# A change to a kernel

A Trainium2 kernel in raw Bass. Each change is traced through the code before it is run; then its result is given, and at the end why.

## The inputs

From the reference program:

~~~python
D_MODEL = 1024
BATCH = 1
SEQ = 256
DEPTH = 1
MLA_HEADS = 16
MLA_Q_RANK = 256
MLA_KV_RANK = 256
MLA_NOPE_DIM = 64
MLA_ROPE_DIM = 32
MLA_QK_DIM = MLA_NOPE_DIM + MLA_ROPE_DIM
MLA_V_DIM = D_MODEL // MLA_HEADS
ROPE_THETA = 10000.0
DIFF_HEADS = 8
DIFF_QK_DIM = 64
DIFF_V_DIM = D_MODEL // DIFF_HEADS
N_EXPERTS = 16
CAPACITY_FACTOR = 2
EXPERT_FF = 2 * D_MODEL
Q_BLOCK = 128
EPS = 1e-6
IN_COLS = (
    MLA_Q_RANK,
    MLA_KV_RANK,
    MLA_ROPE_DIM,
    DIFF_HEADS * 2 * DIFF_QK_DIM,
    DIFF_HEADS * 2 * DIFF_QK_DIM,
    DIFF_HEADS * DIFF_V_DIM,
    D_MODEL,
    D_MODEL,
)
IN_WIDTH = sum(IN_COLS)
HEAD_DIM = 64
CONV_HEADS = 4
ATTN_HEADS = 8
SGU_HEADS = 4
CONV_W = CONV_HEADS * HEAD_DIM
ATTN_W = ATTN_HEADS * HEAD_DIM
SGU_W = SGU_HEADS * HEAD_DIM
D_MIX = CONV_W + ATTN_W + SGU_W
D_IN_PROJ = 3 * CONV_W + 3 * ATTN_W + 2 * SGU_W
CONV_WIDTH = 3
CHUNK = 128
D_FF = 4 * D_MODEL
PLE_DIM = 256
_drawn_inputs = setup_inputs
def setup_inputs(seed=0):
    out = dict(first_inputs(seed))
    for name, value in second_inputs(seed + 1).items():
        if name != "x":
            out[name + "_2"] = value
    return out
def setup_inputs(seed=0):
    import zlib
    import numpy as np
    out = dict(_drawn_inputs(seed))
    spreads = {}
    factors = {'b_gate': 6.916,
     'mla_q_norm_w': 8.0,
     'mla_kv_norm_w': 8.0,
     'mla_q_hnorm_w': 8.0,
     'mla_k_hnorm_w': 8.0,
     'diff_q_hnorm_w': 3.999,
     'diff_k_hnorm_w': 4.744,
     'diff_lambda': 4.988,
     'diff_subln_w': 4.263,
     'ffn_norm_w': 3.595,
     'q_norm_g_2': 112.314,
     'k_norm_g_2': 200.0,
     'sgu_norm_g_2': 42.639,
     'sgu_b_2': 32.473,
     'norm3_g_2': 200.0,
     'norm2_g_2': 6.393,
     'p_2': 4.335,
     'w_ple_gate_2': 6.155,
     'w_ple_proj_2': 4.344}
    for name, (base, spread) in spreads.items():
        noise = np.random.default_rng([zlib.crc32(name.encode()), seed]).standard_normal(out[name].shape)
        drawn = base * np.exp(spread * noise) if base else spread * noise
        out[name] = __import__('jax').numpy.asarray(drawn.astype(out[name].dtype))
    for name, factor in factors.items():
        out[name] = (out[name] * factor).astype(out[name].dtype)
    return out
~~~

## The kernel

This version passes the check below. Parts that the changes do not touch are left out, as marked.

~~~python
from contextlib import ExitStack
import math
import concourse.bass as bass
import concourse.mybir as mybir
F32 = mybir.dt.float32
F32R = mybir.dt.float32r
I32 = mybir.dt.int32
ALU = mybir.AluOpType
ACT = mybir.ActivationFunctionType
AX = mybir.AxisListType.X
P = 128
T = 256
HALVES = T // P
# ... lines 14 to 24 left out
EXPERTS, CAP, FF = 16, 32, 2048
# ... lines 26 to 33 left out
OWN_SLOTS, SLOT = 8, 2048
# ... lines 35 to 42 left out
DENSE_SLOTS = 5
WBUFS = OWN_SLOTS - DENSE_SLOTS
DMA_SCRATCH = 1024
SBUF_BASE = DMA_SCRATCH + 128
# ... lines 47 to 65 left out
RSQRT_MAGIC = float(0x5F3759DF)
def hybrid_blocks(nc, t):
    ctx = ExitStack()
    with ctx:
        used = [SBUF_BASE]
        def sb(name, shape, dt=F32):
            v = nc.alloc_sbuf_tensor_at(name, shape, dt, offset=used[0]).ap()
            used[0] += (math.prod(shape[1:]) * 4 + 31) // 32 * 32
            return v
        def sem(name):
            return ctx.enter_context(nc.semaphore(name))
        spare_slot = sb("spare_slot", [P, WIDE])
        ring_at = used[0]
        ring = sb("ring", [P, OWN_SLOTS, SLOT])
        w_split = nc.alloc_sbuf_tensor_at("w_split", [P, WBUFS, 2, SLOT // 2], F32R,
                                          offset=ring_at + DENSE_SLOTS * SLOT * 4).ap()
        xs = sb("xs", [P, HALVES, D])
        xn = sb("xn", [P, HALVES, D])
        hT_at = used[0]
        hT_hi, hT_lo = sb("hT_hi", [P, KT, T], F32R), sb("hT_lo", [P, KT, T], F32R)
        hT_f = nc.alloc_sbuf_tensor_at("hT_f", [P, KT, T], F32, offset=hT_at).ap()
        hT_slot = nc.alloc_sbuf_tensor_at("hT_slot", [P, WIDE], F32, offset=hT_at).ap()
        ident = sb("ident", [P, P])
        ones = sb("ones", [P, P])
# ... lines 90 to 98 stand in the diff
        stat = sb("stat", [P, 640])
        arena_at = used[0]
        arena = sb("arena", [P, 25 * 1024])
        ps = ctx.enter_context(nc.psum_tensor("ps", [P, 8, 512], F32))
        psf = ps[:, :, :].rearrange("p b n -> p (b n)")
        def at(off, *shape):
            n = math.prod(shape)
            v = arena[:, off:off + n]
            names = "abcd"[:len(shape)]
            if len(shape) > 1:
                v = v.rearrange(f"p ({' '.join(names)}) -> p {' '.join(names)}", **dict(zip(names, shape)))
            return v
        def split_at(name, off, *shape):
            return nc.alloc_sbuf_tensor_at(name, [P, *shape], F32R, offset=arena_at + off * 4).ap()
        K = 1024
# ... lines 114 to 122 left out
        cT = [split_at(n, 18 * K + 1152 + i * K, 2, RT, T) for i, n in enumerate(("cT_hi", "cT_lo"))]
# ... lines 124 to 131 left out
        kr = at(24 * K + 832, HALVES, ROPE)
        posb = at(14 * K, 4, T)
        posi = at(15 * K, 3, T).bitcast(I32)
        EXPERT_RING = 2 * K
        hid_g = at(22 * K, FCOL)
        hid = at(22 * K + 512, FCOL)
        hidT = at(23 * K, 4, P)
        xe = at(23 * K + 512, KT, CAP)
        gated = at(23 * K + 768, HALVES, P)
        scat = at(24 * K, T)
        ye = at(24 * K + 256, DCOL)
        onehot = at(24 * K + 512, HALVES, CAP)
# ... lines 144 to 150 stand in the diff
        sgu_in = at(0, SG, P)
        p_in = at(512, HALVES, PLE)
        wsT = at(0, SG, P)
        pT = [split_at(n, 512 + i * 512, PLE // P, T) for i, n in enumerate(("pT_hi", "pT_lo"))]
        p_f = at(1536, PLE // P, T)
        yT = [split_at(n, (18 + i * 2) * K, KT, T) for i, n in enumerate(("yT_hi", "yT_lo"))]
        a_bT = at(4 * K, 2, T)
        a_hT = at(4 * K + 512, 2, T)
        root_row = at(6 * K, T)
        diag = at(6 * K + 256, T)
        conv = at(5 * K, 2, T + CONVW - 1)
        conv_y = at(5 * K + 520, T)
# ... lines 163 to 175 left out
        fT = [split_at(n, i * 8 * K, DFF // P, T) for i, n in enumerate(("fT_hi", "fT_lo"))]
# ... lines 177 to 186 left out
        sums = [stat[:, 88 + 4 * i:92 + 4 * i] for i in range(2)]
        rec = [stat[:, 96 + 4 * i:100 + 4 * i] for i in range(2)]
        lam, lam_s = stat[:, 104:105], stat[:, 106:108]
        qk_w, qk_w2 = stat[:, 126:127], stat[:, 125:126]
        freq = stat[:, 108:124]
        posc_f = stat[:, 128:136]
        nw = [stat[:, 440 + 64 * i:504 + 64 * i] for i in range(3)]
        ss_kr = stat[:, 232:234]
        ss_d, rstd_d = stat[:, 16:48], stat[:, 48:80]
        ss_o, rstd_o = stat[:, 272:288], stat[:, 288:304]
        rmax, rsum, rinv = stat[:, 304:306], stat[:, 306:308], stat[:, 308:310]
        rstd_0 = stat[:, 310:312]
# ... lines 199 to 205 stand in the diff
        chunk_used, tail_loaded = sem("chunk_used"), sem("tail_loaded")
        split_hi, split_lo, tile_used = sem("split_hi"), sem("split_lo"), sem("tile_used")
        x_loaded, norm_w_loaded = sem("x_loaded"), sem("norm_w_loaded")
        vec_loaded, small_loaded = sem("vec_loaded"), sem("small_loaded")
        late_loaded, pw_raw = sem("late_loaded"), sem("pw_raw")
        gate_bias_loaded = sem("gate_bias_loaded")
        masks_ready = sem("masks_ready")
        vec_done, vec_ready = sem("vec_done"), sem("vec_ready")
        ffn_vec_ready = sem("ffn_vec_ready")
        pw_done, pw_ready = sem("pw_done"), sem("pw_ready")
        tr_done, hi_ready, lo_ready = sem("tr_done"), sem("hi_ready"), sem("lo_ready")
        sq_act, rstd_ready = sem("sq_act"), sem("rstd_ready")
        xn_dve, xn_act, x_ready = sem("xn_dve"), sem("xn_act"), sem("x_ready")
        block_dve, block_act = sem("block_dve"), sem("block_act")
        sq_ready, sq_read = sem("sq_ready"), sem("sq_read")
        c_sq, c_norm = sem("c_sq"), sem("c_norm")
        cT_done, cT_hi, cT_lo = sem("cT_done"), sem("cT_hi"), sem("cT_lo")
        dqk_ready, qk_ready = sem("dqk_ready"), sem("qk_ready")
        lam_in, lam_exp = sem("lam_in"), sem("lam_exp")
        angle_ready, trig_ready = sem("angle_ready"), sem("trig_ready")
        gate_in, gate_ready = sem("gate_in"), sem("gate_ready")
        hT_done, hT_evac, hS_done, hS_read = sem("hT_done"), sem("hT_evac"), sem("hS_done"), sem("hS_read")
        max_ready, exp_done, prob_ready = sem("max_ready"), sem("exp_done"), sem("prob_ready")
        hP_done, hP_evac, hO_done, hO_evac = sem("hP_done"), sem("hP_evac"), sem("hO_done"), sem("hO_evac")
# ... lines 230 to 236 stand in the diff
        xe_ready, silu_done, hid_ready = sem("xe_ready"), sem("silu_done"), sem("hid_ready")
        hidT_done, hidT_ready, ye_ready = sem("hidT_done"), sem("hidT_ready"), sem("ye_ready")
        gated_ready, scat_done, scat_ready = sem("gated_ready"), sem("scat_done"), sem("scat_ready")
        bank_scattered, e_scatter, moe_added = sem("bank_scattered"), sem("e_scatter"), sem("moe_added")
        diag_ready, row_done, row_read, conv_read = sem("diag_ready"), sem("row_done"), sem("row_read"), sem("conv_read")
        gelu_done, v_ready = sem("gelu_done"), sem("v_ready")
        qk2_ready, qkT2_done, qkT2_evac = sem("qk2_ready"), sem("qkT2_done"), sem("qkT2_evac")
        z_done, left_ready, taken_ready = sem("z_done"), sem("left_ready"), sem("taken_ready")
        stick_cleared, left_read, w_ready = sem("stick_cleared"), sem("left_read"), sem("w_ready")
        wT_done, wT_ready, qk_w2_ready = sem("wT_done"), sem("wT_ready"), sem("qk_w2_ready")
        yb_done, y_conv, y_pair, y_gate = sem("yb_done"), sem("y_conv"), sem("y_pair"), sem("y_gate")
# ... lines 248 to 252 left out
        dve_step, act_step, pool_step = sem("dve_step"), sem("act_step"), sem("pool_step")
# ... lines 254 to 299 left out
        def dense_freed(slot):
            r = RING_TURN[slot // 2]
            last = EXPERTS * EXPERT_CHUNKS - 1
            return T1_RELEASES + last - (turn(last) - r) % TURNING + 1
        ALL_EXPERTS = T1_RELEASES + EXPERTS * EXPERT_CHUNKS
# ... lines 305 to 308 left out
        SET = {"A": 0, "B": 4, "C": 1}
        def pieces(name):
            cols = COLS[name]
            n = -(-cols // 512)
            width = cols // n if cols % 512 and cols % 512 < 256 else 512
            return [(c, min(width, cols - c)) for c in range(0, cols, width)]
        def pset(s, h, n=D):
            return psf[:, 512 * SET[s] + h * D:512 * SET[s] + h * D + n]
        def cut_up(name):
            return pieces(name)[0][1] < 512 < COLS[name]
        def two_pieces(src):
            return src.rearrange("p (j c) -> p j c", j=2)[:, :, 0:C_COLS // 2]
# ... lines 321 to 327 stand in the diff
        CORNERS = [(j, h) for j in range(2) for h in range(HALVES)]
        block = ctx.enter_context(nc.Block())
        @block.sync
        def _(sp):
            x_dram = t["x"][0].rearrange("(h p) d -> p h d", p=P)
            sp.dma_start(xs[:, :, :], x_dram).then_inc(x_loaded, 16)
            def load(i):
                slot = i % DENSE_SLOTS
                if i >= n_first and i - DENSE_SLOTS < n_first:
                    sp.wait_ge(chunk_used, dense_freed(slot))
                elif i >= DENSE_SLOTS:
                    sp.wait_ge(split_lo, 2 * (i - DENSE_SLOTS + 1))
# ... lines 340 to 397 left out
            with sp.Fori(1, EXPERTS // PAIR) as pair_i:
# ... lines 399 to 403 left out
            for i, (j, h) in enumerate(CORNERS):
# ... lines 405 to 416 left out
            return EVACS.index(name) + 1
        def half_complete(engine, name, h):
            if h == 0:
                engine.wait_ge(half_done, HALVES_APART.index(name) + 1)
            else:
                engine.wait_ge(tile_used, done(name))
        def corner_complete(engine, name, i):
            if i < len(CORNERS) - 1:
                engine.wait_ge(corner_done, list(CLOSED).index(name) * (len(CORNERS) - 1) + i + 1)
            else:
                engine.wait_ge(tile_used, done(name))
        def corner(name, i):
# ... lines 429 to 434 stand in the diff
            def step(ins):
                count[0] += 1
                ins.then_inc(pool_step, 1)
                pool.wait_ge(pool_step, count[0])
            def mask(buf, fill_in, fill_out, op, pattern, mult):
                step(pool.memset(buf[:, :], fill_in))
                pool.affine_select(out=buf[:, :], in_=buf[:, :], compare_op=op, fill=fill_out, base=0,
                                   pattern=pattern, channel_multiplier=mult).then_inc(masks_ready, 1)
            mask(ident, 0.0, 1.0, ALU.not_equal, [[-1, P]], 1)
            step(pool.memset(raw_mask, 0.0))
            step(pool.affine_select(out=raw_mask, in_=raw_mask, compare_op=ALU.is_gt, fill=-2.0 ** 126, base=1 - P,
                                    pattern=[[1, P]], channel_multiplier=1))
            step(pool.tensor_scalar(never[:, :], raw_mask, 1.0, None, ALU.mult))
            pool.tensor_scalar(ident_r[:, :], ident[:, :], 1.0, None, ALU.mult).then_inc(masks_ready, 1)
            pool.memset(ones[:, :], 1.0).then_inc(masks_ready, 1)
            pool.iota(slot_ids[:, :], pattern=[[1, CAP]], base=1, channel_multiplier=0, allow_small_or_imprecise_dtypes=True).then_inc(masks_ready, 1)
            for i in range(HR):
                f = pool.memset(freq[:, i:i + 1], INV_FREQ[i])
            f.then_inc(masks_ready, 1)
# ... lines 454 to 459 stand in the diff
                pool.tensor_tensor(xn[:, h, :], dq[:, h, :], dq[:, h, :], ALU.mult).then_inc(od_sums, 1)
            pool.wait_ge(od_root, 1)
            for h in range(HALVES):
                od = dq[:, h, :].rearrange("p (n d) -> p n d", d=DV)
                r = rstd_o[:, h * DHEADS:(h + 1) * DHEADS]
                step(pool.tensor_tensor(od, od, r.unsqueeze(2).to_broadcast([P, DHEADS, DV]), ALU.mult))
                step(pool.tensor_tensor(od, od, wl.unsqueeze(1).to_broadcast([P, DHEADS, DV]), ALU.mult))
            pool.sem_inc(od_ready, 1)
            pool.wait_ge(gate_ready, 3)
            cols = slice(D // 2, D)
            pool.tensor_tensor(dq[:, :, cols], dq[:, :, cols], gb[:, :, cols], ALU.mult).then_inc(od_gated, 1)
            pool.wait_ge(hP_done, DHEADS + HEADS)
            step(pool.memset(router_w, 0.0))
            step(pool.tensor_tensor(router_w[:, :, 0:EXPERTS], router[:, :, :],
                                    vec[:, VEC["ffn_norm_w"]:VEC["ffn_norm_w"] + KT].unsqueeze(2).to_broadcast([P, KT, EXPERTS]),
                                    ALU.mult))
            step(pool.tensor_tensor(group_sum, ident[:, 0:EXPERTS], ident[:, CAP:CAP + EXPERTS], ALU.add))
            step(pool.tensor_tensor(group_sum, group_sum, ident[:, 2 * CAP:2 * CAP + EXPERTS], ALU.add))
            pool.tensor_tensor(group_sum, group_sum, ident[:, 3 * CAP:3 * CAP + EXPERTS], ALU.add).then_inc(router_w_ready, 1)
            pool.wait_ge(gather_done, 1)
            pool.wait_ge(pw_raw, 3)
            step(pool.affine_select(out=wsT, in_=wsT, compare_op=ALU.is_ge, fill=0.0, base=0, pattern=[[0, SG], [1, P]],
                                    channel_multiplier=-1))
# ... lines 483 to 485 left out
            pool.wait_ge(moe_added, 4 * EXPERTS + 4)
# ... lines 487 to 492 left out
        def _(act):
# ... lines 494 to 503 left out
            def square_half():
                act.activation(xn[:, 0, :], xs[:, 0, :], ACT.Square, accum_out=ss_x[:, 0:1]).then_inc(sq_act, 1)
# ... lines 506 to 508 left out
            def high_stage(s, base, weight, kts=range(KT)):
                for kt in kts:
# ... lines 511 to 513 left out
                    act.activation(hT_hi[:, kt, :], ps[:, base + kt // 2, (kt % 2) * T:(kt % 2 + 1) * T], ACT.Copy,
# ... lines 515 to 533 left out
            act.activation(xn[:, 1, :], xs[:, 1, :], ACT.Square, accum_out=ss_x[:, 1:2])
# ... lines 535 to 541 left out
            for j in range(2):
                for h in range(HALVES):
                    act.activation(sq[:, (2 * j + h) * RANK:(2 * j + h + 1) * RANK], c_sb[:, h, j * RANK:(j + 1) * RANK], ACT.Square,
                                   accum_out=ss_c[:, 2 * j + h:2 * j + h + 1]).then_inc(c_sq, 1)
            for h in range(HALVES):
                act.activation(sq[:, D + h * ROPE:D + (h + 1) * ROPE], c_sb[:, h, 2 * RANK:C_COLS], ACT.Square,
                               accum_out=ss_kr[:, h:h + 1]).then_inc(c_sq, 1)
# ... lines 549 to 609 left out
            for i in range(DHEADS + 1):
# ... lines 611 to 626 left out
                if i >= 1:
                    u = i - 1
                    act.wait_ge(max_ready, u + 1)
                    for j in range(4):
                        e = act.activation(diff_scores[u % 3][:, j, :], diff_scores[u % 3][:, j, :], ACT.Exp,
                                           bias=mxn[u % 2][:, j:j + 1], accum_out=sums[u % 2][:, j:j + 1])
# ... lines 633 to 638 left out
            for i in range(HEADS + 1):
# ... lines 640 to 650 left out
                if i >= 1:
# ... lines 652 to 654 left out
                    for h in range(HALVES):
                        e = act.activation(scores[u % 2][:, h, :], ps[:, 5, h * T:(h + 1) * T], ACT.Exp,
                                           bias=mxn[u % 2][:, h:h + 1], scale=QK ** -0.5, accum_out=sums[u % 2][:, h:h + 1])
# ... lines 658 to 674 left out
            for i, (j, h) in enumerate(CORNERS):
                cols = slice(j * 512, (j + 1) * 512)
                act.wait_ge(x_ready, i + 1)
                square = act.activation(xn[:, h, cols], xs[:, h, cols], ACT.Square, accum_out=ss_corner[:, h, j:j + 1])
# ... lines 679 to 686 left out
            for h in range(HALVES):
                e = act.activation(logit[:, h, :], ps[:, 4, h * EXPERTS:(h + 1) * EXPERTS], ACT.Exp, bias=rmax[:, h:h + 1],
# ... lines 689 to 696 left out
            with act.Fori(0, EXPERTS // PAIR) as pair_i:
# ... lines 698 to 822 left out
            for i, (j, h) in enumerate(CORNERS):
# ... lines 824 to 827 left out
        def _(dve):
            count = [0]
            def step(ins):
                count[0] += 1
                ins.then_inc(dve_step, 1)
                dve.wait_ge(dve_step, count[0])
            def roots(ss, out, n, dim, ready=None, between=None):
                v, a, y = nw[0][:, 0:n], nw[1][:, 0:n], nw[2][:, 0:n]
                step(dve.tensor_scalar(v, ss, 1.0 / dim, EPS, ALU.mult, ALU.add))
                step(dve.tensor_scalar(a.bitcast(I32), v.bitcast(I32), 1, None, ALU.logical_shift_right))
                step(dve.tensor_scalar(y.bitcast(I32), a.bitcast(I32), -1.0, RSQRT_MAGIC, ALU.mult, ALU.add))
                step(dve.tensor_scalar(v, v, -0.5, None, ALU.mult))
                for k in range(3):
                    step(dve.tensor_tensor(a, y, y, ALU.mult))
                    step(dve.tensor_tensor(a, a, v, ALU.mult))
                    last = dve.scalar_tensor_tensor(out if k == 2 else y, a, 1.5, y, ALU.add, ALU.mult)
# ... lines 844 to 848 left out
            def square_half():
                step(dve.scalar_tensor_tensor(xn[:, 1, :], xs[:, 1, :], 1.0, xs[:, 1, :], ALU.mult, ALU.mult,
                                              accum_out=ss_x[:, 1:2]))
# ... lines 852 to 867 left out
            def low_stage(s, base, weight, kts=range(KT)):
                for kt in kts:
                    if kt % 2 == 0:
                        dve.wait_ge(hi_ready, KT * STAGES.index(s) + kt + 2)
                    src = ps[:, base + kt // 2, (kt % 2) * T:(kt % 2 + 1) * T]
# ... lines 873 to 889 left out
            dve.wait_ge(vec_done, 1)
# ... lines 891 to 901 left out
            dve.wait_ge(vec_done, 2)
# ... lines 903 to 920 left out
            for i, (op, c) in enumerate(((ALU.arith_shift_right, 12), (ALU.bitwise_and, 4095))):
# ... lines 922 to 933 left out
            def distances(h):
# ... lines 935 to 937 left out
                step(dve.scalar_tensor_tensor(posb[:, 2, :], posb[:, 2, :], 4096.0, posb[:, 3, :], ALU.mult, ALU.add))
# ... lines 939 to 947 left out
            step(dve.tensor_scalar(turns, ang, 1.0 / (2 * math.pi), ROUND, ALU.mult, ALU.add))
            step(dve.tensor_scalar(turns, turns, -ROUND, None, ALU.add))
            for c in TWO_PI_PARTS:
                step(dve.scalar_tensor_tensor(ang, turns, -c, ang, ALU.mult, ALU.add))
            step(dve.tensor_scalar(sin_a, ang, PI_BELOW, -PI_BELOW, ALU.min, ALU.max))
            step(dve.tensor_scalar(ang, ang, math.pi / 2, None, ALU.add))
            step(dve.tensor_scalar(tmp, ang, math.pi, -2 * math.pi, ALU.is_gt, ALU.mult))
            step(dve.tensor_tensor(ang, ang, tmp, ALU.add))
# ... lines 956 to 963 left out
            dve.tensor_reduce(lam_s, lam_t, AX, ALU.add).then_inc(lam_in, 1)
            step(dve.tensor_tensor(rows("mla_q_hnorm_w")[:, 0:NOPE], rows("mla_q_hnorm_w")[:, 0:NOPE],
                                   rows("mla_k_hnorm_w")[:, 0:NOPE], ALU.mult))
            def head_sums(n, src, out):
                dve.wait_ge(sq_ready, n + 1)
                dve.tensor_reduce(out, src, AX, ALU.add).then_inc(sq_read, 1)
# ... lines 970 to 972 left out
            def diff_scale(buf):
                v = buf.rearrange("p h (n d) -> p (h n) d", d=DQK)
                dve.tensor_tensor(v, v, rstd_d.unsqueeze(2).to_broadcast([P, 2 * HEADS, DQK]), ALU.mult).then_inc(dqk_ready, 1)
            def rotate(x1, x2, cos, sin, t1, t2, third=None):
# ... lines 977 to 982 left out
                if third in (None, 2):
                    step(dve.tensor_tensor(x2, x2, cos, ALU.mult))
                    step(dve.tensor_tensor(x2, x2, t1, ALU.add))
            def rope(third):
                q4 = q.rearrange("p h (n d) -> p h n d", d=QK)
                full = [P, HALVES, HEADS, HR]
                rotate(q4[:, :, :, NOPE:NOPE + HR], q4[:, :, :, NOPE + HR:QK], cos_t.unsqueeze(2).to_broadcast(full),
                       sin_t.unsqueeze(2).to_broadcast(full), *rope_t, third=third)
# ... lines 991 to 1011 left out
            step(dve.tensor_scalar(lam, lam_s[:, 0:1], LAM_INIT, lam_s[:, 1:2], ALU.add, ALU.subtract))
            dve.wait_ge(trig_ready, 1)
            sin_t, cos_t = (trig[:, i, :].rearrange("p (h i) -> p h i", h=HALVES) for i in (4, 5))
            step(dve.tensor_tensor(kr, c_sb[:, :, 2 * RANK:C_COLS],
                                   rows("mla_k_hnorm_w")[:, NOPE:QK].unsqueeze(1).to_broadcast([P, HALVES, ROPE]), ALU.mult))
# ... lines 1017 to 1028 left out
            step(dve.tensor_tensor(ss_k.rearrange("p (h n) -> p h n", h=HALVES), ss_k.rearrange("p (h n) -> p h n", h=HALVES),
                                   ss_kr.unsqueeze(2).to_broadcast([P, HALVES, HEADS]), ALU.add))
# ... lines 1031 to 1042 left out
            step(dve.tensor_tensor(qh, qh, rstd_q.unsqueeze(2).to_broadcast([P, n_heads, QK]), ALU.mult))
            low_parts("dv", 5, 7)
            step(dve.tensor_tensor(qh, qh, rows("mla_q_hnorm_w").unsqueeze(1).to_broadcast([P, n_heads, QK]), ALU.mult))
# ... lines 1046 to 1048 left out
            def gate_bias(name, g, h):
                dve.wait_ge(tile_used, done(name))
                dve.scalar_tensor_tensor(g[:, h, :], pset(SETS[name], h), rstd_0[:, h:h + 1], bgate,
                                         ALU.mult, ALU.add).then_inc(gate_in, 1)
            for i in range(1, DHEADS + 2):
                if i - 1 < DHEADS:
# ... lines 1055 to 1059 left out
                    for m in range(2):
                        dve.scalar_tensor_tensor(s[:, 2 * m:2 * m + 2, :].rearrange("p h k -> p (h k)"),
                                                 dist.rearrange("p h k -> p (h k)"), -2.0 ** (-8.0 * (u + 1) / DHEADS),
                                                 ps[:, 5 + m, :], ALU.mult, ALU.add).then_inc(hS_read, 1)
# ... lines 1064 to 1085 left out
                if i == 5 or i == 6:
                    kh = kf[:, i - 5, :].rearrange("p (n d) -> p n d", d=QK)[:, :, 0:NOPE]
                    r = rstd_k[:, (i - 5) * HEADS:(i - 4) * HEADS]
                    dve.tensor_tensor(kh, kh, r.unsqueeze(2).to_broadcast([P, HEADS, NOPE]), ALU.mult).then_inc(qk_ready, 1)
                if i == 7:
                    wide = [P, HALVES, HEADS, ROPE]
                    dve.tensor_tensor(kf.rearrange("p h (n d) -> p h n d", d=QK)[:, :, :, NOPE:QK],
                                      kr.unsqueeze(2).to_broadcast(wide),
                                      rstd_k.rearrange("p (h n) -> p h n", h=HALVES).unsqueeze(3).to_broadcast(wide),
# ... lines 1095 to 1103 left out
            for i in range(1, HEADS + 3):
# ... lines 1105 to 1141 left out
                if i == 6:
                    dve.wait_ge(od_sums, HALVES)
                    step(dve.tensor_reduce(ss_o, sq.rearrange("p (n d) -> p n d", d=DV), AX, ALU.add))
                if i == 7:
                    roots(ss_o, rstd_o, 2 * DHEADS, DV, od_root)
            for i in range(2):
# ... lines 1148 to 1151 left out
                dve.tensor_tensor(ga[:, :, c], ga[:, :, c], dq[:, :, c], ALU.add).then_inc(merged_ready, 1)
            low_stage("merge", 0, None)
            low_parts("out", 3)
            def add_product(name):
                for h in range(HALVES):
                    half_complete(dve, name, h)
                    dve.tensor_tensor(xs[:, h, :], pset(SETS[name], h), xs[:, h, :], ALU.add).then_inc(x_ready, 1)
            def add_corner(name, i):
                j, h = CORNERS[i]
                x = xs[:, h, j * 512:(j + 1) * 512]
                corner_complete(dve, name, i)
                dve.tensor_tensor(x, corner(name, i), x, ALU.add).then_inc(x_ready, 1)
            for i in range(3):
                add_corner("out", i)
            for b in (0, 1):
                dve.wait_ge(tr_done, 4 * TRANSPOSED.index("ffn") + b + 1)
                dve.tensor_copy(hT_f[:, 2 * b:2 * b + 2, :], ps[:, b, :].rearrange("p (k t) -> p k t", k=2)).then_inc(router_dve, 1)
            add_corner("out", 3)
            dve.wait_ge(sq_act, 2)
# ... lines 1171 to 1183 stand in the diff
            for h in range(HALVES):
                dve.tensor_scalar(aff[:, h, :], logit[:, h, :], rinv[:, h:h + 1], None, ALU.mult).then_inc(aff_ready, 1)
            dve.wait_ge(affT_done, 1)
            r0 = ps[0:EXPERTS, 5, 0:T]
            src = r0
            for k in range(CAP // 8):
                step(dve.max(top8[:, k, :], src))
                if k + 1 < CAP // 8:
# ... lines 1192 to 1207 stand in the diff
            with dve.Fori(0, EXPERTS // PAIR) as pair_i:
                for j_e in range(PAIR):
                    e = pair_i * PAIR + j_e
                    for h in range(HALVES):
                        dve.tensor_scalar(onehot[:, h, :], slot_ids[:, :], slot_t[:, h, bass.ds(e, 1)], None,
                                          ALU.is_equal).then_inc(onehot_ready, 1)
                    dve.wait_ge(scat_done, e + 1)
                    for h in range(HALVES):
                        dve.tensor_scalar(gated[:, h, :].rearrange("p (j s) -> p j s", s=CAP),
                                          slot_ids[:, :].unsqueeze(1).to_broadcast([P, P // CAP, CAP]), slot_t[:, h, bass.ds(e, 1)], aff[:, h, bass.ds(e, 1)],
                                          ALU.is_equal, ALU.mult).then_inc(gated_ready, 1)
                    dve.wait_ge(gather_done, e + 1)
                    w = ffn_vec[:, :].unsqueeze(2).to_broadcast([P, KT, CAP])
                    dve.tensor_tensor(xe, ps[:, 1, 0:KT * CAP].rearrange("p (k s) -> p k s", k=KT), w, ALU.mult).then_inc(xe_ready, 1)
# ... lines 1222 to 1225 left out
                    for j in range(4):
# ... lines 1227 to 1231 left out
                        dve.tensor_tensor(xv, ps[:, 4 + j, :].rearrange("p (h d) -> p h d", h=HALVES), xv, ALU.add
# ... lines 1233 to 1239 left out
            dve.wait_ge(moe_added, 4 * EXPERTS + 4)
# ... lines 1241 to 1244 left out
            for h in range(HALVES):
                dve.tensor_scalar(diag[:, h * P:(h + 1) * P], ident[:, :], rstd_x[:, h:h + 1], None, ALU.mult).then_inc(diag_ready, 1)
# ... lines 1247 to 1252 left out
            def scaled_qk(h):
                n = slice(2 * SHEADS * h, 2 * SHEADS * (h + 1))
                dve.tensor_tensor(qk2[:, h, :].rearrange("p (n d) -> p n d", d=SHD),
                                  pset(SETS["qk2"], h).rearrange("p (n d) -> p n d", d=SHD),
                                  rstd_d[:, n].unsqueeze(2).to_broadcast([P, 2 * SHEADS, SHD]), ALU.mult).then_inc(qk2_ready, 1)
# ... lines 1258 to 1283 left out
            def gating_scale():
                roots(ss_d[:, 0:2 * SG], rstd_d[:, 0:2 * SG], 2 * SG, SGU // SG)
                v = cv2.rearrange("p h (n d) -> p (h n) d", d=SGU // SG)
                step(dve.tensor_tensor(v, v, rstd_d[:, 0:2 * SG].unsqueeze(2).to_broadcast([P, 2 * SG, SGU // SG]), ALU.mult))
                dve.tensor_tensor(cv2, cv2, rows("sgu_norm_g_2").unsqueeze(1).to_broadcast([P, HALVES, SGU]),
                                  ALU.mult).then_inc(cv_ready, 1)
            def gated_unit():
                dve.wait_ge(sv_done, 1)
                for g in range(SG):
# ... lines 1293 to 1295 left out
                    dve.scalar_tensor_tensor(yc[:, :, g * w:(g + 1) * w], s, b, u2[:, :, g * w:(g + 1) * w], ALU.add,
# ... lines 1297 to 1300 left out
            r2 = root_row.unsqueeze(1).to_broadcast([P, 2, T])
# ... lines 1302 to 1310 left out
            def convolution(ct):
# ... lines 1312 to 1315 left out
                for j in range(1, CONVW):
                    step(dve.scalar_tensor_tensor(conv_y, conv[:, ct, j:j + T], w[j], conv_y, ALU.mult, ALU.add))
                step(dve.tensor_tensor(conv_y, conv_y, a_bT[:, ct, :], ALU.mult))
                split_y(conv_y.unsqueeze(1), MIXED_AT["conv"][ct], y_conv)
            def stick_weights(p):
                dve.wait_ge(left_ready, p + 1)
                dve.tensor_tensor_scan(stick, left[p % 2], whole_stick, 0.0, ALU.mult, ALU.add).then_inc(left_read, 1)
# ... lines 1323 to 1328 left out
            def split_pair(p):
                dve.wait_ge(yb_done, p + 1)
                split_y(ps[:, 3, 0:T].unsqueeze(1), MIXED_AT["pair"][p], y_pair)
# ... lines 1332 to 1390 left out
            def add_down(i):
# ... lines 1392 to 1394 left out
                dve.scalar_tensor_tensor(x, corner("down", i), rstd_2[:, h:h + 1], x, ALU.mult, ALU.add).then_inc(x_ready, 1)
# ... lines 1396 to 1409 left out
            for i, (j, h) in enumerate(CORNERS):
# ... lines 1411 to 1413 left out
                dve.tensor_tensor(gate2[:, h, cols], xs[:, h, cols], gate2[:, h, cols], ALU.add).then_inc(out_ready, 1)
        @block.tensor
        def _(pe):
# ... lines 1417 to 1421 left out
            def transpose_bank(src, base, b, halves):
                for h in halves:
                    for kt in (2 * b, 2 * b + 1):
                        m = pe.transpose(ps[:, base + b, (kt % 2) * T + h * P:(kt % 2) * T + (h + 1) * P],
                                         src[:, h, kt * P:(kt + 1) * P], ident[:, :])
                return m
            def transposes(s, src, base, ready=None):
                for h in range(HALVES):
                    if ready is not None:
                        ready(h)
                    for b in range(4):
                        m = transpose_bank(src, base, b, [h])
# ... lines 1434 to 1437 left out
            def tiles(name, left, kts=None, piece=None, ready=None):
                parts = list(enumerate(pieces(name)))
# ... lines 1440 to 1473 left out
            def opening(name, left, ready, bank_free):
# ... lines 1475 to 1478 left out
                for i, (j, h) in enumerate(CORNERS):
# ... lines 1480 to 1488 left out
            def closing(name, left, ready=None, between=None):
                first_kt = TILES[name] - CLOSED[name]
                for i, (j, h) in enumerate(CORNERS):
# ... lines 1492 to 1512 left out
            def tiles_T(name, kts=None, ready=None):
                for kt in kts if kts is not None else range(TILES[name]):
# ... lines 1515 to 1519 left out
                    def pass_T(ct, part_w, left, start, stop):
                        return pe.matmul(ps[:, SET[SETS[name]] + ct // 2, (ct % 2) * T:(ct % 2 + 1) * T],
                                         w[:, part_w, ct * P:(ct + 1) * P], left[:, kt, :], start=start, stop=stop,
                                         skip_group_check=True)
# ... lines 1524 to 1532 left out
            def keep_clock(bank, n):
                for _ in range(n):
                    pe.matmul(ps[:, bank, 0:P], ident[:, :], ident[:, :], start=True, stop=True)
# ... lines 1536 to 1539 left out
            keep_clock(7, WARM_START)
# ... lines 1541 to 1543 left out
            pe.transpose(ps[:, 4, 0:KT], vec_rows[0:KT, :], ident[0:KT, 0:KT]).then_inc(vec_done, 1)
# ... lines 1545 to 1547 left out
            for r in range(IN_ROWS):
                pe.transpose(ps[:, 0, NVEC + r * IN_CHUNKS:NVEC + (r + 1) * IN_CHUNKS], ffn_rows[:, r::IN_ROWS],
                             ident[0:IN_CHUNKS, 0:IN_CHUNKS])
            pe.transpose(ps[:, 0, 0:NVEC], vec_rows[:, :], ident[0:NVEC, 0:NVEC]).then_inc(vec_done, 1)
# ... lines 1552 to 1556 left out
            for j in range(2):
                for kt in range(RT):
                    for h in range(HALVES):
                        c0 = j * RANK + kt * P
                        m = pe.transpose(ps[:, 4 + j, kt * T + h * P:kt * T + (h + 1) * P], c_sb[:, h, c0:c0 + P], ident[:, :])
# ... lines 1562 to 1575 left out
            def diff_probs(u):
# ... lines 1577 to 1579 left out
                for kb in range(2):
                    for h in range(HALVES):
                        m = pe.transpose(ps[:, 7, kb * T + h * P:kb * T + (h + 1) * P],
                                         diff_scores[u % 3][:, h, kb * P:(kb + 1) * P], ident[:, :])
# ... lines 1584 to 1594 left out
            def diff_transposes(u):
# ... lines 1596 to 1599 left out
                for j, buf in enumerate((dq, dk)):
                    for h in range(HALVES):
                        m = pe.transpose(ps[:, 4, j * T + h * P:j * T + (h + 1) * P], buf[:, h, u * P:(u + 1) * P], ident[:, :])
# ... lines 1603 to 1629 left out
            for i in range(HEADS + 3):
                if i < HEADS:
# ... lines 1632 to 1635 left out
                    for j, buf in enumerate((q, kf)):
                        for h in range(HALVES):
                            m = pe.transpose(ps[0:QK, 4, j * T + h * P:j * T + (h + 1) * P], buf[:, h, i * QK:(i + 1) * QK], ident[:, :])
# ... lines 1639 to 1655 left out
                if 0 <= i - 2 < HEADS:
# ... lines 1657 to 1659 left out
                    for kb in range(2):
                        for h in range(HALVES):
                            m = pe.transpose(ps[:, 6, kb * T + h * P:kb * T + (h + 1) * P], scores[u % 2][:, h, kb * P:(kb + 1) * P], ident[:, :])
# ... lines 1663 to 1678 left out
            keep_clock(3, WARM_MERGE)
            for kt in range(KT):
                pe.wait_ge(merged_ready, 1 if kt < KT // 2 else 2)
                for h in range(HALVES):
                    m = pe.transpose(ps[:, kt // 2, (kt % 2) * T + h * P:(kt % 2) * T + (h + 1) * P],
                                     ga[:, h, kt * P:(kt + 1) * P], ident[:, :])
# ... lines 1685 to 1693 left out
            def router_parts(kts):
                for kt in kts:
                    j = kt % (P // CAP)
                    m = pe.matmul(ps[j * CAP:(j + 1) * CAP, 5, 0:T], router_w[:, kt, :], hT_f[:, kt, :],
                                  start=kt < P // CAP, stop=kt >= KT - P // CAP, skip_group_check=True)
# ... lines 1699 to 1718 left out
            for h in range(HALVES):
                m = pe.matmul(ps[:, 4, h * EXPERTS:(h + 1) * EXPERTS], parts[:, h * P:(h + 1) * P], group_sum,
                              start=True, stop=True)
            m.then_inc(logit_done, 1)
            keep_clock(7, WARM_SOFTMAX)
            pe.wait_ge(aff_ready, 2)
            for h in range(HALVES):
                m = pe.transpose(ps[0:EXPERTS, 5, h * P:(h + 1) * P], aff[:, h, :], ident[:, :])
            m.then_inc(affT_done, 1)
            pe.wait_ge(late_loaded, 32)
            for g in range(SG):
                m = pe.transpose(ps[:, 0, g * P:(g + 1) * P], sgu_in[:, g, :], ident[:, :])
            m.then_inc(pw_done, 1)
            for kt in range(PLE // P):
                for h in range(HALVES):
# ... lines 1734 to 1743 stand in the diff
            pe.wait_ge(pw_raw, 3)
            for s in (scat_done, hidT_done, e_scatter):
                pe.sem_inc(s, 1)
            def expert(e, last, weights):
                pe.wait_ge(onehot_ready, 2 * e + 2)
                pe.wait_ge(hid_ready, e + 1)
                for kt in range(KT):
                    for h in range(HALVES):
                        m = pe.matmul(ps[:, 1, kt * CAP:(kt + 1) * CAP], xn[:, h, kt * P:(kt + 1) * P], onehot[:, h, :],
                                      start=h == 0, stop=h == HALVES - 1)
                m.then_inc(gather_done, 1)
                pe.wait_ge(gated_ready, 2 * e + 2)
                pe.wait_ge(ye_ready, e + 1)
                for h in range(HALVES):
                    m = pe.transpose(ps[:, 3, 256 + h * P:256 + (h + 1) * P], gated[:, h, :], ident[:, :])
                m.then_inc(scat_done, 1)
                pe.wait_ge(xe_ready, e + 1)
                for bank in range(2):
                    for c in range(IN_CHUNKS):
                        w = weights(bank * IN_CHUNKS + c)
                        w = w.rearrange("p (r f) -> p r f", r=IN_ROWS)
                        for r in range(IN_ROWS):
                            kt = c * IN_ROWS + r
                            for j in range(4):
                                m = pe.matmul(ps[j * CAP:(j + 1) * CAP, bank, :], xe[:, kt, :], w[:, r, j * FCOL:(j + 1) * FCOL],
                                              start=kt == 0, stop=kt == KT - 1, skip_group_check=True)
                        m.then_inc(chunk_used, 1)
                pe.wait_ge(hid_ready, e + 2)
                for r in range(OUT_ROWS):
                    m = pe.transpose(ps[:, 2, r * P:(r + 1) * P], hid[:, r::OUT_ROWS], ident[:, :])
# ... lines 1774 to 1776 left out
                for c in range(OUT_CHUNKS):
                    if last and c >= OUT_CHUNKS - 2:
                        keep_clock(0, WARM_LAST)
                    w = weights(2 * IN_CHUNKS + c)
                    w = w.rearrange("p (r d) -> p r d", r=OUT_ROWS)
                    for r in range(OUT_ROWS):
                        if c == OUT_CHUNKS - 1 and r == OUT_ROWS - 1:
                            pe.wait_ge(tail_loaded, 16 * (e + 1))
                        for j in range(4):
                            m = pe.matmul(ps[j * CAP:(j + 1) * CAP, 3, 0:DCOL], hidT[:, r, c * CAP:(c + 1) * CAP],
                                          w[:, r, j * DCOL:(j + 1) * DCOL], start=c == 0 and r == 0,
                                          stop=c == OUT_CHUNKS - 1 and r == OUT_ROWS - 1, skip_group_check=True)
# ... lines 1789 to 1791 left out
                for j in range(4):
                    for h in range(HALVES):
                        m = pe.matmul(ps[:, 4 + j, h * DCOL:(h + 1) * DCOL], scat[j * CAP:(j + 1) * CAP, h * P:(h + 1) * P],
                                      ye[j * CAP:(j + 1) * CAP, :], start=True, stop=True)
# ... lines 1796 to 1804 left out
            with pe.Fori(1, EXPERTS // PAIR) as pair_i:
# ... lines 1806 to 1812 left out
            keep_clock(0, WARM_MIX)
            for b in range(4):
                pe.wait_ge(moe_added, 4 * EXPERTS + b + 1)
# ... lines 1816 to 1819 left out
            pe.matmul(ps[:, 3, 0:T], ones[:, :], diag, start=True, stop=True).then_inc(row_done, 1)
# ... lines 1821 to 1824 left out
            for j in range(SATT // P):
                for i in range(2):
                    for h in range(HALVES):
                        m = pe.transpose(ps[:, 4 + j, i * T + h * P:i * T + (h + 1) * P],
                                         qk2[:, h, i * SATT + j * P:i * SATT + (j + 1) * P], ident[:, :])
# ... lines 1830 to 1838 left out
            def pair_turned(p):
                pe.wait_ge(w_ready, p + 1)
                pe.wait_ge(wT_ready, p)
                for m in range(2):
                    for b, to in ((0, 0), (2, P), (1, T)):
                        o = TURNED + SC * m + to
                        last = pe.transpose(psf[:, o:o + P], parted[:, SC * m + b * P:SC * m + (b + 1) * P], ident[:, :])
                last.then_inc(wT_done, 1)
            def pair_output(p):
                pe.wait_ge(wT_ready, p + 1)
                pe.wait_ge(y_pair, p)
                for m in range(2):
# ... lines 1851 to 1853 left out
                    pe.matmul(ps[r, 3, 0:T], v2[:, 0, u * SHD:(u + 1) * SHD], w[:, 0:T], start=True, stop=False,
                              skip_group_check=True)
                    last = pe.matmul(ps[r, 3, P:T], v2[:, 1, u * SHD:(u + 1) * SHD], w[:, T:SC], start=False, stop=True,
                                     skip_group_check=True)
# ... lines 1858 to 1896 left out
            for kt in range(SGU // P):
                for h in range(HALVES):
                    m = pe.transpose(ps[:, 0, kt * T + h * P:kt * T + (h + 1) * P], yc[:, h, kt * P:(kt + 1) * P], ident[:, :])
# ... lines 1900 to 1943 left out
~~~

## The check

Each version is built for the chip and then run in the instruction-level simulator with its race detector on. The run must end, and the outputs must be finite and agree with the reference within bounds. A version can fail by a data race, a semaphore race, a deadlock, NaN or inf, wrong values, a read of memory that it has not written, or a refusal by the build. The simulator fills memory that was never written with NaN and refuses most reads of bytes that still belong to an earlier tile.

## Change 1, to the kernel above

~~~diff
--- before.py
+++ after.py
@@ -90,9 +90,15 @@
         never = sb("never", [P, P], F32R)
         ident_r = sb("ident_r", [P, P], F32R)
         slot_ids = sb("slot_ids", [P, CAP])
+        rows_at = used[0]
         vec_rows = sb("vec_rows", [NVEC, P])
+        upto_f = nc.alloc_sbuf_tensor_at("upto_f", [P, P], F32, offset=rows_at).ap()
+        upto = nc.alloc_sbuf_tensor_at("upto", [P, P], F32R, offset=rows_at).ap()
         vec = sb("vec", [P, NVEC])
+        rows_at = used[0]
         ffn_rows = sb("ffn_rows", [IN_CHUNKS, P * IN_ROWS])
+        ones_r = nc.alloc_sbuf_tensor_at("ones_r", [P, P], F32R, offset=rows_at).ap()
+        picked = nc.alloc_sbuf_tensor_at("picked", [P, 2, HALVES, EXPERTS], F32R, offset=rows_at + P * 4).ap()
         ffn_vec = sb("ffn_vec", [P, KT])
         row = sb("row", [P, NROW])
         router = sb("router", [P, KT, EXPERTS])
@@ -144,7 +150,8 @@
         logit = at(24 * K + 576, HALVES, EXPERTS)
         aff = at(24 * K + 608, HALVES, EXPERTS)
         slot_t = at(24 * K + 640, HALVES, EXPERTS)
-        routing = at(22 * K, 5, T)[0:EXPERTS]
+        ranked = at(24 * K + 672, 2, HALVES, EXPERTS)
+        routing = at(22 * K, 2, T)[0:EXPERTS]
         router_w = at(23 * K + 512, KT, CAP)
         parts = at(24 * K, T)
         group_sum = at(24 * K + 896, EXPERTS)
@@ -199,7 +206,6 @@
         rstd_2 = stat[:, 632:634]
         posc = sb("posc", [P, HALVES, 3], I32)
         top8 = sb("top8", [EXPERTS, 4, 8])
-        rcount = sb("rcount", [EXPERTS, 2])
         dense_loaded = [sem(f"dense_loaded{i}") for i in range(DENSE_SLOTS)]
         slot_loaded = [sem(f"slot_loaded{i}") for i in range(TURNING)]
         spare_loaded, last_arena_loaded, hT_loaded = sem("spare_loaded"), sem("last_arena_loaded"), sem("hT_loaded")
@@ -230,7 +236,9 @@
         od_sums, od_root, od_ready = sem("od_sums"), sem("od_root"), sem("od_ready")
         od_gated, merged_ready = sem("od_gated"), sem("merged_ready")
         logit_done, rmax_ready, rexp_done, aff_ready = sem("logit_done"), sem("rmax_ready"), sem("rexp_done"), sem("aff_ready")
-        affT_done, slot_done, slotT_done, onehot_ready = sem("affT_done"), sem("slot_done"), sem("slotT_done"), sem("onehot_ready")
+        affT_done, onehot_ready = sem("affT_done"), sem("onehot_ready")
+        least_ready, least_done = sem("least_ready"), sem("least_done")
+        count_ready, picked_ready, ranks_done = sem("count_ready"), sem("picked_ready"), sem("ranks_done")
         gather_done = sem("gather_done")
         router_act, router_dve, router_w_ready = sem("router_act"), sem("router_dve"), sem("router_w_ready")
         parts_done, parts_read = sem("parts_done"), sem("parts_read")
@@ -321,7 +329,7 @@
         N_VEC = len(VEC_ROWS) - 1 + len(HALF_ROWS) + 1
         SPARE_AFTER = 20
         WARM_START, WARM_MERGE = 9, 6
-        WARM_SOFTMAX, WARM_CHOICE, WARM_GATHER = 4, 24, 2
+        WARM_SOFTMAX, WARM_CHOICE, WARM_LEAST, WARM_GATHER = 4, 13, 2, 4
         WARM_LAST, WARM_MIX = 4, 2
         TURNED = 6 * 512
         MIXED_AT = {"pair": (0, 1, 4, 5), "conv": (2, 3)}
@@ -429,6 +437,7 @@
             j, h = CORNERS[i]
             return pset(SETS[name], h)[:, j * 512:(j + 1) * 512]
         raw_mask = hid[:, 0:P]
+        ranks = ps[:, 6, 64:128].rearrange("p (k h e) -> p k h e", k=2, h=HALVES)
         @block.gpsimd
         def _(pool):
             count = [0]
@@ -454,6 +463,12 @@
             wl = row[:, ROW["diff_subln_w"]:ROW["diff_subln_w"] + DV]
             pool.wait_ge(small_loaded, 16 * N_SMALL)
             step(pool.tensor_scalar(wl, wl, 1.0 - LAM_INIT, None, ALU.mult))
+            pool.wait_ge(vec_done, 2)
+            step(pool.memset(upto_f, 1.0))
+            step(pool.affine_select(out=upto_f, in_=upto_f, compare_op=ALU.is_ge, fill=0.0, base=0, pattern=[[1, P]],
+                                    channel_multiplier=-1))
+            pool.tensor_scalar(upto, upto_f, 1.0, None, ALU.mult).then_inc(count_ready, 1)
+            pool.tensor_scalar(ones_r, ones[:, :], 1.0, None, ALU.mult).then_inc(count_ready, 1)
             pool.wait_ge(hO_evac, DHEADS)
             pool.wait_ge(sq_read, 5)
             for h in range(HALVES):
@@ -1171,13 +1186,12 @@
             step(dve.tensor_tensor(ss_x, ss_corner[:, :, 0], ss_corner[:, :, 1], ALU.add))
             roots(ss_x, rstd_x, 2, D, rstd_ready)
             dve.wait_ge(rstd_ready, 2)
-            work, sel, eq, cum, zero = (routing[:, i, :] for i in range(5))
+            work, least_row = routing[:, 0, :], routing[:, 1, 0:P]
             dve.wait_ge(logit_done, 1)
             lp = ps[:, 4, 0:HALVES * EXPERTS].rearrange("p (h e) -> p h e", h=HALVES)
             step(dve.tensor_reduce(rmax, lp, AX, ALU.max))
             dve.scalar_tensor_tensor(rmax, rmax, -1.0, rstd_x, ALU.mult, ALU.mult).then_inc(rmax_ready, 1)
             dve.tensor_scalar(by_rows(xn[:, 1, :]), by_chunks(xs[:, 1, :]), rstd_x[:, 1:2], None, ALU.mult).then_inc(xn_dve, 1)
-            step(dve.memset(zero, 0.0))
             dve.wait_ge(rexp_done, 1)
             step(dve.tensor_reduce(rsum, logit, AX, ALU.add))
             step(dve.reciprocal(rinv, rsum))
@@ -1192,16 +1206,15 @@
                     step(dve.match_replace(work, top8[:, k, :], src, -1.0))
                     src = work
             least = top8[:, CAP // 8 - 1, 7:8]
-            step(dve.tensor_scalar(sel, r0, least, None, ALU.is_gt, ALU.add, accum_out=rcount[:, 0:1]))
-            step(dve.tensor_scalar(rcount[:, 1:2], rcount[:, 0:1], -1.0, float(CAP), ALU.mult, ALU.add))
-            step(dve.tensor_scalar(eq, r0, least, None, ALU.is_equal))
-            step(dve.tensor_tensor_scan(cum, eq, zero, 0.0, ALU.add, ALU.add))
-            step(dve.scalar_tensor_tensor(eq, cum, rcount[:, 1:2], eq, ALU.is_le, ALU.mult))
-            step(dve.tensor_tensor(sel, sel, eq, ALU.add))
-            step(dve.tensor_tensor_scan(cum, sel, zero, 0.0, ALU.add, ALU.add))
-            dve.tensor_tensor(cum, cum, sel, ALU.mult).then_inc(slot_done, 1)
-            dve.wait_ge(slotT_done, 1)
-            step(dve.tensor_copy(slot_t, ps[:, 6, 0:HALVES * EXPERTS].rearrange("p (h e) -> p h e", h=HALVES)))
+            dve.tensor_copy(least_row, least.to_broadcast([EXPERTS, P])).then_inc(least_ready, 1)
+            dve.wait_ge(least_done, 1)
+            bound = ps[:, 6, 0:EXPERTS].unsqueeze(1).to_broadcast([P, HALVES, EXPERTS])
+            for k, op in enumerate((ALU.is_gt, ALU.is_equal)):
+                dve.tensor_tensor(picked[:, k], aff, bound, op).then_inc(picked_ready, 1)
+            dve.wait_ge(picked_ready, 2)
+            dve.wait_ge(ranks_done, 1)
+            step(dve.tensor_tensor(ranked, ranks, picked[:, :, :, :].bitcast(F32), ALU.mult))
+            step(dve.tensor_tensor(slot_t, ranked[:, 0], ranked[:, 1], ALU.add))
             dve.sem_inc(hid_ready, 1)
             dve.sem_inc(moe_added, 4)
             dve.wait_ge(ffn_vec_ready, 1)
@@ -1734,10 +1747,17 @@
                     m = pe.transpose(ps[:, 1, kt * T + h * P:kt * T + (h + 1) * P], p_in[:, h, kt * P:(kt + 1) * P], ident[:, :])
             m.then_inc(pw_done, 1)
             keep_clock(7, WARM_CHOICE)
-            pe.wait_ge(slot_done, 1)
+            pe.wait_ge(least_ready, 1)
+            pe.transpose(ps[:, 6, 0:EXPERTS], routing[:, 1, 0:P], ident[0:EXPERTS, 0:EXPERTS]).then_inc(least_done, 1)
+            keep_clock(7, WARM_LEAST)
+            pe.wait_ge(count_ready, 2)
+            pe.wait_ge(picked_ready, 2)
+            pe.matmul(ranks, upto, picked[:, :, :, :], start=True, stop=False, skip_group_check=True)
+            pe.matmul(ranks[:, :, 1, :], ones_r, picked[:, :, 0, :], start=False, stop=False, skip_group_check=True)
             for h in range(HALVES):
-                m = pe.transpose(ps[:, 6, h * EXPERTS:(h + 1) * EXPERTS], routing[:, 3, h * P:(h + 1) * P], ident[0:EXPERTS, 0:EXPERTS])
-            m.then_inc(slotT_done, 1)
+                m = pe.matmul(ranks[:, 1], ones_r, picked[:, 0, h].unsqueeze(1).to_broadcast([P, HALVES, EXPERTS]),
+                              start=False, stop=h == HALVES - 1, skip_group_check=True)
+            m.then_inc(ranks_done, 1)
             keep_clock(7, WARM_GATHER)
             pe.wait_ge(xn_act, 1)
             pe.wait_ge(xn_dve, 1)
~~~

### Trace

1. Hunks in order.
- SBUF aliases: `upto_f` (F32) and `upto` (F32R) [128,128] on `vec_rows`; `ones_r` on the first 512 B of `ffn_rows`, `picked` [128,2,2,16] F32R at +512 B.
- `ranked` at arena 24K+672, 64 floats; `routing` shrinks from 5 to 2 rows.
- `rcount` removed.
- Semaphores: `slot_done`, `slotT_done` out; `least_ready`, `least_done`, `count_ready`, `picked_ready`, `ranks_done` in.
- Warm-up counts on bank 7 change.
- `ranks` = PSUM bank 6, columns 64:128, as [k,h,e].
- Pool: builds `upto`, `ones_r` after `vec_done >= 2`.
- DVE: `zero` and its memset removed; `least_row` named.
- DVE: scans replaced by broadcast, two compares, multiply, add.
- PE: one transpose into bank 6 columns 0:16, four matmuls into `ranks`.

2. Extents. `vec_rows` has free size P = 512 B, which is exactly `upto`. `ffn_rows` holds P·IN_ROWS floats, and `picked` ends at 512 + 256 = 768 B. `kt = c * IN_ROWS + r` covers KT = 8, and a weight chunk is IN_ROWS × FF (4·FCOL, FCOL = 512). The value of IN_ROWS is left out. The strided read `ffn_rows[:, r::IN_ROWS]` and a loop over r suggest at least 2, giving 1024 B; with 1, `picked` would overrun `ffn_vec`. The expert ring slot size is not printed, so this stays a small open risk. `ranked` covers 672..736, after `slot_t` (640..672) and below `kr` (832) and `group_sum` (896). SBUF use shrinks by `rcount`.

3. Does Pool overwrite rows that PE still reads? PE reads `ffn_rows` in the transposes at line 1548, then `pe.transpose(ps[:, 0, 0:NVEC], vec_rows[:, :], ...).then_inc(vec_done, 1)` gives the second increment. The Trainium skill, "TensorE: Matmul & The Clock Gate", states that matmuls start and end in program order, so `vec_done >= 2` covers every printed reader. `pool.wait_ge(vec_done, 2)` closes this. The loads into the rows landed before those transposes read them. Other readers could only be in omitted lines.

4. Pool neighbours. The memset and `affine_select` are each under `step`. `pool.tensor_scalar(upto, upto_f, ...)` is one in-place instruction at the same addresses, converting F32 to F32R, and PE reads only the `upto` name. `ones_r` reads `ones`, whose memset increments `masks_ready`, on which Pool has no printed wait. The `step` on `wl` follows it. A Pool instruction completes when all eight cores finish, and each core serves its own partitions in order, so the later completion lies after the memset. `ident_r` from `ident` relies on less than that. The mask keeps 1 where i − p ≥ 0, so `upto[p,i]` = 1 for p ≤ i, an inclusive prefix over tokens. `count_ready` reaches 2 only when both instructions finish.

5. Threshold path. The last `max` is under `step`, so `least` is complete. `least_row` is `routing[:,1,0:128]`, written by the copy and read by PE after `least_ready >= 1`. The removed memset's `step` guarded only `zero`; the next instruction follows `dve.wait_ge(rexp_done, 1)`, and `count` adjusts itself. The transpose gives [128,16] with every row holding the 16 thresholds. It is the second pass through PE for these values: `aff` was transposed into bank 5, and is now compared in SBUF against the returned value. `is_equal` needs bit-exact fp32 transposes. The Trainium skill, "PSUM — Partial Sum Buffer", says transposes write the input dtype uncast, which supports equality.

6. Compares. `dve.tensor_tensor(picked[:, k], aff, bound, op)` has one PSUM input. `aff` was written without a DVE `step`, but PE waited `aff_ready >= 2` before `affT_done`, which DVE waited on. The two compares write disjoint halves. `picked` overlays `ffn_rows`, last read before `vec_done` reached 2, which DVE waits at line 901. `dve.wait_ge(picked_ready, 2)` orders DVE's later read of `picked`.

7. Bank 6 in time. The transpose follows `least_ready`, the DVE reads of `bound` follow `least_done`, the matmuls follow `picked_ready >= 2`, and the DVE read of `ranks` follows `ranks_done`. `keep_clock` stays on bank 7. Earlier bank 6 readers (the `out` corners) are followed by the DVE chain to `least_ready`. The later writer is the scatter `ps[:, 4 + j]` with j = 2, inside `expert`, which waits `onehot_ready`, issued after the `slot_t` step. No two engines meet on the bank.

8. Accumulation bits. Matmul 1, `start=True`, clears bank 6's bits and writes columns 64:128, setting them on all 128 partitions. Matmul 2 adds into columns 80:96 and 112:128, a strided output. Matmuls 3 and 4 add into 96:128. All land on set bits, so they accumulate. The transposed thresholds in 0:16 are consumed before the clear and keep their data anyway.

9. Values. With G0, G1 the per-half counts above the threshold and E0 the ties in half 0:
- gt, h=0: prefix0; gt, h=1: prefix1 + G0. Range 1..G.
- eq, h=0: prefix + G0 + G1; eq, h=1: prefix + E0 + G0 + G1. Range G+1 upward in token order.
With no ties G = 31 and the threshold token gets slot 32. With G = 30 and three ties, the slots are 31, 32, 33; 33 matches no `slot_ids` value (base 1, 32 entries), so that token is dropped, the same as the old `cum <= CAP − G` rule. Masking by `picked` zeroes the rest, and gt and eq are disjoint, so the sum is one rank. Slot numbering differs from before, but `onehot` and `gated` both use `slot_t`, so gather and scatter agree. Counts up to 256 of 0/1 products are exact.

10. Operand legality. All four matmuls have F32R on both sides, written as F32R by Pool and DVE, with outputs from partition 0 over 128 partitions and at most 64 columns. Matmuls 3 and 4 stream a moving operand with step 0; matmul 2 has strided moving and output patterns; N is 64 or 32 with even inner runs of 16. Dim 0 steps one row throughout. Whether the builder accepts a zero-step moving operand or mismatched shapes in F32R, the Trainium skill does not say; this stays open. The `.bitcast(F32)` read is the same width. Semaphores grow by a net three; the total cannot be formed from the printed lines.

11. Deadlock. PE waits `count_ready` late, while Pool produces it after `small_loaded` and `vec_done`, both early. The new Pool wait precedes `hO_evac` and depends on PE's opening transposes, which need only the masks that Pool issued earlier. `least_ready` → `least_done` → `picked_ready` → `ranks_done` alternates without a cycle, each single-use outside the loops.

12. Weighing. No printed line shows a race, an unwritten read or a wrong slot. The riskiest new access is Pool's overwrite of `vec_rows` and `ffn_rows`, closed by `pool.wait_ge(vec_done, 2)`. Residual risks are a build refusal of the broadcast F32R matmul, the unstepped read of `ones`, and the size of `ffn_rows`. The forecast is a pass.

Verdict before the run: it passes the check (chance of passing: 77 in 100).

### Result

The version passed the check. It also gave the right result on a Trainium2 chip.

## Why change 1 passed

A near version failed with a data race:

~~~text
PsumBankConflict: PSUM bank conflict (core 0): DVE READ(ps) and the earlier PE WRITE(ps) both use PSUM bank 7, partitions 0-31, and nothing orders them: the earlier instruction is PE instruction #1243 and engine DVE is only synchronized with PE instructions through #1239.
Prior Instruction I-5032 :  PE Matmult out=[dt.float32@ps_set+3584:[[4096, 128], [1, 128]]] in=[dt.float32@ident_58_set:[[128, 128], [1, 128]], dt.float32@ident_58_set:[[128, 128], [1, 128]]] start_tensor_calc=True stop_tensor_calc=True tile_size=(128, 128) tile_position=(0, 0) 
[cut]
~~~

From that version to this one:

~~~diff
--- before.py
+++ after.py
@@ -438,5 +438,5 @@
             return pset(SETS[name], h)[:, j * 512:(j + 1) * 512]
         raw_mask = hid[:, 0:P]
-        ranks = ps[:, 7, 256:320].rearrange("p (k h e) -> p k h e", k=2, h=HALVES)
+        ranks = ps[:, 6, 64:128].rearrange("p (k h e) -> p k h e", k=2, h=HALVES)
         @block.gpsimd
         def _(pool):
~~~

The change holds because `ranks = ps[:, 6, 64:128]` keeps the new accumulator out of the warm-up bank. After `m.then_inc(ranks_done, 1)` PE runs `keep_clock(7, WARM_GATHER)`: four `ident` × `ident` matmuls into `ps[:, 7, 0:P]` that increment no semaphore. DVE reads `ranks` after `dve.wait_ge(ranks_done, 1)`, so its read is unordered against those four.

The rule comes from the Trainium skill, "PSUM — Partial Sum Buffer": two engines on one bank × quadrant at once collide even at different addresses, raising an error and mostly corrupting the read. The message applies the same rule.

The near version put `ranks` at `ps[:, 7, 256:320]`, disjoint from columns 0:128 but in the same bank. The message names a PE write at `ps_set+3584` (7 × 512), 128 columns wide, with `ident` on both sides: a `keep_clock` matmul. DVE is synchronized through #1239 and the write is #1243; the gap of 4 equals `WARM_GATHER`. The DVE side is cut from the message and is likely the multiply that forms `ranked`.

The same warm-up stands in the passing version, protected by the differing bank. On bank 6 the accesses alternate under `least_ready`, `least_done`, `picked_ready` and `ranks_done`, and the next printed writer, the scatter into `ps[:, 4 + j]`, lies behind `onehot_ready`. The near version on a chip: not run.

The trace in hindsight. Step 7 decided it with "`keep_clock` stays on bank 7", though step 12 ranked Pool's overwrite of the rows as riskier than the bank choice.

Step 11 is false in "need only the masks": those transposes also read `vec_rows` and `ffn_rows`, which must be loaded first, under waits that are left out. Step 4 is false in "relies on less than that": three instructions under `step` stand between the `affine_select` that writes `ident` and the read that forms `ident_r`, the same kind of cover that `ones_r` has. Step 6 miscounts a line: `dve.wait_ge(vec_done, 2)` follows the left-out lines 891 to 901, so it is line 902.

Resting on left-out lines or a guess: step 2 (`IN_ROWS`), step 7 (the `out` corners on bank 6; `SETS` is not printed), step 3 (other readers of the rows).

The result settles the open doubts: the build accepts the zero-step F32R operand, the unstepped read of `ones` raised no race, `picked` did no harm, and the chip run supports the `is_equal` compare for these inputs.

To carry over. When a change places a new PSUM result, list every matmul issued after the one that signals it, unsignalled warm-up matmuls included, and check that none writes the same bank and quadrant while another engine reads it. Disjoint columns within the bank give no protection.
